# A change to a kernel

A Trainium2 kernel in raw Bass. Each change is traced through the code before it is run; then its result is given, and at the end why.

## The inputs

From the reference program:

~~~python
D_MODEL = 1024
BATCH = 1
SEQ = 512
DEPTH = 1
HG_HEADS = 8
HG_DK = 128
HG_DV = 128
HG_CHUNK = 64
RET_HEADS = 4
RET_DK = 256
RET_DV = 512
RET_CHUNK = 128
ROPE_BASE = 10000.0
PEER_HEADS = 8
PEER_NKEYS = 128
PEER_N_EXPERTS = PEER_NKEYS * PEER_NKEYS
PEER_QDIM = 256
PEER_HALF = PEER_QDIM // 2
PEER_TOPK = 16
PEER_BLOCK = 128
NORM_EPS = 1e-6
IN_SIZES = (HG_HEADS * HG_DK, HG_HEADS * HG_DK, HG_HEADS * HG_DV, HG_HEADS * HG_DV,
            RET_HEADS * RET_DK, RET_HEADS * RET_DK, RET_HEADS * RET_DV, RET_HEADS * RET_DV,
            D_MODEL, D_MODEL)
IN_WIDTH = (2 * HG_HEADS * HG_DK + 2 * HG_HEADS * HG_DV + 2 * RET_HEADS * RET_DK
            + 2 * RET_HEADS * RET_DV + 2 * D_MODEL)
CHUNK = 64
Q_BLOCK = 128
MIX = D_MODEL
W_LRU = MIX // 2
LRU_BLOCKS = 8
LRU_BW = W_LRU // LRU_BLOCKS
LRU_C = 8.0
CONV_A = 4
SB_HEADS = 4
SB_DH = MIX // 4 // SB_HEADS
SB_W = SB_HEADS * SB_DH
DF_HEADS = 4
DF_DV = MIX // 4 // DF_HEADS
DF_DQK = DF_DV // 2
CONV_FF = 3
def setup_inputs(seed=0):
    out = dict(first_inputs(seed))
    for name, value in second_inputs(seed + 1).items():
        if name != "x":
            out[name + "_2"] = value
    return out
def setup_inputs(seed=0):
    import zlib
    import numpy as np
    out = dict(_drawn_inputs(seed))
    spreads = {}
    factors = {'hg_norm_w': 3.133,
     'norm1_g_2': 3.236,
     'conv_a_b_2': 8.264,
     'b_rgate_2': 35.489,
     'b_igate_2': 33.208,
     'lam_k1_2': 8.0,
     'subln_g_2': 28.252,
     'norm2_g_2': 11.278,
     'conv_ff_b_2': 23.251,
     'final_g_2': 22.973}
    for name, (base, spread) in spreads.items():
        noise = np.random.default_rng([zlib.crc32(name.encode()), seed]).standard_normal(out[name].shape)
        drawn = base * np.exp(spread * noise) if base else spread * noise
        out[name] = __import__('jax').numpy.asarray(drawn.astype(out[name].dtype))
    for name, factor in factors.items():
        out[name] = (out[name] * factor).astype(out[name].dtype)
    return out
~~~

## The kernel

This version passes the check below. Parts that the changes do not touch are left out, as marked.

~~~python
import numpy as np
import concourse.bass as bass
from concourse import mybir
F32 = mybir.dt.float32
F32R = mybir.dt.float32r
U32 = mybir.dt.uint32
ACT = mybir.ActivationFunctionType
ALU = mybir.AluOpType
AX = mybir.AxisListType
P = 128
D = 1024
T = 512
KT = D // P
# ... lines 14 to 32 left out
DF_HEADS, DF_DV, DF_DQK = 4, 64, 32
# ... lines 34 to 60 left out
class Count:
# ... lines 62 to 66 left out
    def due(self, sem, n=1, back=0):
        self.base[sem.name] = self.base.get(sem.name, 0) + n
        value = least = self.base[sem.name] - back
        for reg, deltas, first in self.loops:
            step = deltas.get(sem.name, 0)
            if step:
                value = value + reg * step
                least += step * first
        assert least >= 0 or isinstance(value, int), sem.name
        return max(value, 0) if isinstance(value, int) else value
    def once(self, body, *args):
        before = dict(self.base)
        body(*args)
        self.delta = {s: v - before.get(s, 0) for s, v in self.base.items() if v != before.get(s, 0)}
# ... lines 81 to 93 left out
def build(nc, x, weights, vectors, tables, keys, lru_gates, out):
# ... lines 95 to 104 left out
    h_hi = place("h_hi", [P, KT, T], 32 * KB, F32R)
    h_lo = place("h_lo", [P, KT, T], 48 * KB, F32R)
    X0 = 64 * KB
    resid = place("resid", [P, KT, T], X0)
# ... lines 109 to 117 left out
    gains = place("gains", [P, 24], GAIN0)
# ... lines 119 to 214 left out
    bank = [nc.alloc_psum_tensor(f"bank{n}", [P, T], F32) for n in range(2)]
# ... lines 216 to 242 left out
    acc_read_act, acc_read_dve, tok_read = (sem(n) for n in (
        "acc_read_act", "acc_read_dve", "tok_read"))
    act_step, sq_done, root_done, bounds_exp, logf_done, head_ready = (sem(n) for n in (
        "act_step", "sq_done", "root_done", "bounds_exp", "logf_done", "head_ready"))
# ... lines 247 to 254 left out
    dve_step, eps_set, ones_set, h_ready, bounds_shifted, f_done = (sem(n) for n in (
        "dve_step", "eps_set", "ones_set", "h_ready", "bounds_shifted", "f_done"))
# ... lines 257 to 262 left out
    gains_ready, gains_root, plain_hi, sq_staged, sq_added, sum_done = (sem(n) for n in (
        "gains_ready", "gains_root", "plain_hi", "sq_staged", "sq_added", "sum_done"))
# ... lines 265 to 273 left out
    hot_ready, weighted, ew_ready, x_added, lam_abs = (sem(n) for n in (
        "hot_ready", "weighted", "ew_ready", "x_added", "lam_abs"))
# ... lines 276 to 280 left out
        "ff_silu", "ff_ready", "down_read", "final_done"))
    START, at = {}, 0
    for name, n in STREAM:
        START[name] = at
        at += n
    START["end"] = at
    ACT_READ, at = {}, 0
    for name, n in (("hf", 8), ("hq", 8), ("rqk", 16), ("gates", 16),
# ... lines 289 to 294 stand in the diff
    OUT_BANK = (5, 0, 1, 2, 3, 4, 2, 3)
    DF_SPREAD_BANK = (7, 4)
    MIXED = {0: 1, 1: 2, 2: 3, 6: 4, 3: 5, 7: 6}
    def recurrence_bank(n):
        return (bank[0], bank[1]) if n % 2 else (bank[6], bank[7])
    def first_logits_bank(h, j):
        return bank[j % 2 if h else 2 + j % 2]
    def one(t, i):
# ... lines 303 to 307 left out
    def f32(t):
        return t.bitcast(F32)
# ... lines 310 to 312 left out
    def _(sp):
# ... lines 314 to 323 left out
        def opening(i):
            for s in range(RAW):
                sp.dma_start(resid[:, 2 * s:2 * s + 2, :], x[:, 2 * s:2 * s + 2, :]).then_inc(x_part[s], 16)
# ... lines 327 to 383 left out
    def _(pool):
# ... lines 385 to 387 left out
        def split(slot, held=2):
# ... lines 389 to 393 left out
            nc.gpsimd.tensor_tensor(w_lo[:, pair, :], w_raw[:, slot, :], f32(w_hi[:, pair, :]), ALU.subtract).then_inc(split_done, 1)
# ... lines 395 to 429 left out
        def held_split(p):
# ... lines 431 to 440 left out
            nc.gpsimd.tensor_tensor(lo[:], w_raw[:, slot, :], f32(hi[:]), ALU.subtract).then_inc(split_done, 1)
# ... lines 442 to 452 left out
        for j in range(0, KT, 2):
            pool.wait_ge(last_squared, j + 2)
            nc.gpsimd.tensor_tensor(last_sq[:, j, :], last_sq[:, j, :], last_sq[:, j + 1, :], ALU.add).then_inc(sq_paired, 1)
        pool.wait_ge(rstd_f_ready, 2)
        for k in range(5, KT):
            pool.wait_ge(last_gained, k + 1)
            nc.gpsimd.tensor_tensor(final[:, k, :], resid[:, k, :], rstd[:], ALU.mult).then_inc(final_pool, 1)
    @block.tensor
    def _(pe):
        c = Count(pe, pe_passed)
        mm = nc.tensor.matmul
        def settle():
            pe.wait_ge(acc_read_act, c.due(acc_read_act, 0))
# ... lines 466 to 471 left out
        def tile_fm(p, rhs_hi, rhs_lo, acc, first=True, last=True):
            pe.wait_ge(split_done, c.due(split_done))
            for k in range(KT):
                col = slice(k * P, (k + 1) * P)
                ins = three(acc, w_hi[:, p, col], w_lo[:, p, col], rhs_hi[:, k, :], rhs_lo[:, k, :],
                            first and k == 0, last and k == KT - 1)
            ins.then_inc(tile_done, 1)
        def tiles_fm(n, rhs_hi, rhs_lo, read):
            def two(i):
                for p in range(2):
                    pe.wait_ge(read, c.due(read, 1, back=2))
                    tile_fm(p, rhs_hi, rhs_lo, bank[p][:])
            c.repeat(n // 2, two)
# ... lines 485 to 492 stand in the diff
                mm(acc, w_hi[:, 0, col], h_hi[:, k, :], start=k == 0, stop=False)
                mm(acc, w_lo[:, 0, col], h_hi[:, k, :], start=False, stop=False)
            for k in range(KT):
                pe.wait_ge(h_ready, c.due(h_ready))
                ins = mm(acc, w_hi[:, 0, k * P:(k + 1) * P], h_lo[:, k, :], start=False, stop=k == KT - 1)
            ins.then_inc(tile_done, 1)
        def last_plain(p, acc):
            pe.wait_ge(split_done, c.due(split_done))
            for k in range(KT):
                col = slice(k * P, (k + 1) * P)
                ins = three(acc, w_hi[:, p, col], w_lo[:, p, col], h_hi[:, k, :], h_lo[:, k, :], k == 0, k == KT - 1)
                if k < KT - 1:
                    ins.then_inc(part_free, 1)
            ins.then_inc(tile_done, 1)
        def first_normed(p, acc):
            pe.wait_ge(split_done, c.due(split_done))
            for k in range(KT):
                col = slice(k * P, (k + 1) * P)
                pe.wait_ge(h_ready, c.due(h_ready))
                ins = three(acc, w_hi[:, p, col], w_lo[:, p, col], h_hi[:, k, :], h_lo[:, k, :], k == 0, k == KT - 1)
            ins.then_inc(tile_done, 1)
# ... lines 514 to 527 stand in the diff
                    last_plain(u % 2, acc)
# ... lines 529 to 536 stand in the diff
                late_sum()
            for p in range(2):
                pe.wait_ge(plain_read, before + 1 + max(u for u in range(plain) if PLAIN_BANK[u] == p))
                if p == 0:
                    first_normed(p, bank[p][:])
                else:
                    tile_fm(p, h_hi, h_lo, bank[p][:])
            c.due(read, 2)
            pe.wait_ge(plain_read, before + plain)
            if n > plain + 2:
                tiles_fm(n - plain - 2, h_hi, h_lo, read)
        def group_tm(between=None, at=2, fresh=False, between_at=2):
            for j in range(4):
# ... lines 550 to 552 left out
                for k2 in range(2):
                    k = 2 * j + k2
                    col = slice(k2 * 512, k2 * 512 + 512)
                    for tt in range(TT):
# ... lines 557 to 560 left out
                        mm(o, h_hi[:, k, tok], w_hi[:, j % 2, col], start=k == 0, stop=False)
                        mm(o, h_hi[:, k, tok], w_lo[:, j % 2, col], start=False, stop=False)
                        ins = mm(o, h_lo[:, k, tok], w_hi[:, j % 2, col], start=False, stop=k == KT - 1)
                ins.then_inc(tile_done, 1)
        pe.wait_ge(ones_set, c.due(ones_set))
        fresh_fm(16, 4, 1, acc_read_act, also_read=4)
# ... lines 567 to 570 left out
        pe.wait_ge(acc_read_act, c.due(acc_read_act, 0))
        pe.wait_ge(tok_read, TT)
        def tile_part(p, acc, part):
            if part == 0:
                pe.wait_ge(acc_read_act, c.due(acc_read_act, 1, back=2))
                pe.wait_ge(split_done, c.due(split_done))
            for k in (2 * part, 2 * part + 1):
                col = slice(k * P, (k + 1) * P)
                ins = three(acc, w_hi[:, p, col], w_lo[:, p, col], h_hi[:, k, :], h_lo[:, k, :], k == 0, k == KT - 1)
# ... lines 580 to 631 left out
        def ret_head(i):
# ... lines 633 to 639 left out
            tiles_fm(2, h_hi, h_lo, acc_read_act)
# ... lines 641 to 648 left out
            for m in range(4):
                if m == 2:
                    tiles_fm(2, h_hi, h_lo, acc_read_act)
# ... lines 652 to 655 left out
        dense_fm(24, h_hi, h_lo, gated)
# ... lines 657 to 661 left out
        def ret_tile(half, acc):
            pe.wait_ge(split_done, c.due(split_done))
            for k in range(KT):
                col = slice(k * P, (k + 1) * P)
                ins = three(acc, w_hi[:, half, col], w_lo[:, half, col], or_hi[:, k % TT, 2 * half + k // TT, :], or_lo[:, half * KT + k, :],
# ... lines 667 to 693 left out
        pe.wait_ge(acc_read_dve, c.due(acc_read_dve, 0, back=1))
        fresh_fm(16, 4, 0, acc_read_act)
# ... lines 696 to 703 left out
        pe.wait_ge(score_read, c.due(score_read, 0, back=4))
# ... lines 705 to 719 left out
        tiles_fm(TURN_AT, h_hi, h_lo, acc_read_act)
        pe.wait_ge(score_read, c.due(score_read, 0))
        turn(0)
        tiles_fm(LEAD_TILES - TURN_AT, h_hi, h_lo, acc_read_act)
        its = LOT_BATCHES // HOTS
        for lot in range(TT * LOTS):
            def mixed(first=0, next_choices=0):
                gate_batches()
                for k in range(LOT_TILES[lot]):
                    p = (first + k) % 2
                    pe.wait_ge(acc_read_act, c.due(acc_read_act, 1, back=2))
                    tile_fm(p, h_hi, h_lo, bank[p][:])
# ... lines 732 to 739 left out
        tiles_fm(NKEYS - LEAD_TILES - LOT_BATCHES // HOTS * sum(LOT_TILES), h_hi, h_lo, acc_read_act)
        pe.wait_ge(gate_read, c.due(gate_read, 0))
        pe.wait_ge(acc_read_act, c.due(acc_read_act, 0))
# ... lines 743 to 750 left out
                            col = slice(e * 512 + m * P, e * 512 + m * P + P)
                            ins = three(bank[half * 4 + m][:], w_hi[:, half, col], w_lo[:, half, col],
                                        ew_hi[:, q * 2 + e, :], ew_lo[:, q * 2 + e, :],
                                        first and q == 0 and e == 0, last and q == 1 and e == 1)
                            if last and q == 1 and e == 1 and half == 1 and m < 3:
                                ins.then_inc(bank_summed, 1)
                    ins.then_inc(tile_done, 1)
        n = NKEYS // 4
# ... lines 759 to 765 stand in the diff
                pe.wait_ge(conv_done, 4 * n + 4)
            else:
                pe.wait_ge(lru_scanned, n - 1)
            gate_r, gate_i = recurrence_bank(n)
            mm(gate_r[:], lru_w[:, n, :], lru_y[n][:], start=True, stop=True)
            mm(gate_i[:], lru_w[:, 4 + n, :], lru_y[n][:], start=True, stop=True).then_inc(lru_gate_done, 1)
        group_tm(lambda: [lru_gate(n) for n in range(2)], between_at=1)
        for n in range(2, LRU_TILES):
# ... lines 774 to 789 left out
        def sb_tails(h, j):
# ... lines 791 to 797 left out
            acc = bank[j % 2]
            for j2 in range(j, TT):
                ins = mm(acc[:, (j2 - j) * P:T - j * P], t_("later") if j2 == j else ones[:], sbw[:, j2, 0:T - j2 * P],
# ... lines 801 to 820 left out
        def df_turn(h, i):
# ... lines 822 to 824 left out
            else:
                pe.wait_ge(acc_read_act, LATE + 2)
# ... lines 827 to 853 left out
        def late_part(n, parts):
            acc = bank[4 if n == 1 else 5]
            for part in parts:
                if part == 0:
                    if n < 2:
                        pe.wait_ge(tok_read, c.due(tok_read, 0, back=n))
                    else:
                        pe.wait_ge(acc_read_act, LATE + (1 if n == 2 else n))
                    pe.wait_ge(split_done, c.due(split_done))
                for k in (2 * part, 2 * part + 1):
                    col = slice(k * P, (k + 1) * P)
                    ins = three(acc[:], w_hi[:, n % 2, col], w_lo[:, n % 2, col], h_hi[:, k, :], h_lo[:, k, :],
# ... lines 866 to 910 left out
        pe.wait_ge(acc_read_act, LATE + 6)
# ... lines 912 to 931 left out
        def out_part(n, k, first=False):
            acc = bank[OUT_BANK[n]]
# ... lines 934 to 941 left out
            return three(acc[:], hi[:, col], lo[:, col], mix_hi[:, k, :], mix_lo[:, k, :], first, k == KT - 1)
        h = 2
        df_sums(0)
        pe.wait_ge(acc_read_act, LATE + 8)
# ... lines 946 to 1016 left out
        pe.wait_ge(acc_read_dve, c.due(acc_read_dve, 0, back=1))
# ... lines 1018 to 1031 left out
        pe.wait_ge(ff_ready, c.due(ff_ready, 0, back=1))
        pe.wait_ge(acc_read_act, c.due(acc_read_act, 0))
        pe.wait_ge(acc_read_dve, c.due(acc_read_dve, 0, back=2))
# ... lines 1035 to 1056 left out
    def _(act):
        c = Count(act, act_passed)
        fn = nc.scalar.activation
# ... lines 1060 to 1062 left out
        def evac(n, where, func=ACT.Copy, scale=1.0, first=0):
            def two(i):
                for p in range(2):
                    act.wait_ge(tile_done, c.due(tile_done))
                    fn_at(one(where, i * 2 + (first + p)), bank[p][:], func, scale=scale).then_inc(acc_read_act, 1)
            c.repeat(n // 2, two)
        def evac_tm(groups, where):
            def group(g):
                act.wait_ge(tile_done, c.due(tile_done, 4))
                for tt in range(TT):
                    fn_at(where[:, tt, bass.ds(g * 512, 512)], bank[2 + tt][:], ACT.Copy).then_inc(tok_read, 1)
                    act.wait_ge(tok_read, c.due(tok_read))
            c.repeat(groups, group)
        def squares(k, scale=1.0, at=2):
            act.wait_ge(sq_added, c.due(sq_added, 1, back=2))
            fn(bank[at + k % 2][:], resid[:, k, :], ACT.Square, scale=scale).then_inc(sq_staged, 1)
        def plain_part(k, gain):
            fn(h_hi[:, k, :], resid[:, k, :], ACT.Copy, scale=gain).then_inc(plain_hi, 1)
        def root(least):
            act.wait_ge(sum_done, c.due(sum_done))
            fn(bank[7][:], bank[7][:], ACT.Sqrt, scale=1.0 / D, bias=least).then_inc(root_done, 1)
            act.wait_ge(rstd_ready, c.due(rstd_ready))
            fn(bank[7][:], rstd[:], ACT.Copy).then_inc(rstd_spread, 1)
        def norm_parts(plain):
            for k in range(KT):
# ... lines 1088 to 1090 left out
                else:
                    act.wait_ge(tile_done, c.due(tile_done, plain))
                fn(h_hi[:, k, :], bank[2 + k % 3][:], ACT.Copy).then_inc(norm_hi, 1)
        def root_table():
            fn(tiny[:, 63:64], eps[:], ACT.Sqrt).then_inc(act_step, 1)
            act.wait_ge(act_step, c.due(act_step))
# ... lines 1097 to 1099 left out
        for k in range(KT):
            if k % 2 == 0:
                act.wait_ge(x_part[k // 2], 16)
            plain_part(k, v("norm_mix", k))
            squares(k)
        act.wait_ge(gains_ready, c.due(gains_ready, 2))
        fn(gains[:, 8:16], gains[:, 8:16], ACT.Sqrt).then_inc(gains_root, 1)
# ... lines 1107 to 1111 left out
        for u in range(4):
            act.wait_ge(plain_read, c.due(plain_read))
            fn(hk[:, u, :], hk[:, u, :], ACT.Sigmoid).then_inc(acc_read_act, 1)
        evac(4, hk, ACT.Sigmoid, first=4)
        evac(2, hq_, ACT.Copy, HG_DK ** -0.5)
        act.wait_ge(f_done, c.due(f_done))
        fn(hb[:], hb[:], ACT.Ln).then_inc(logf_done, 1)
        evac(6, hq_, ACT.Copy, HG_DK ** -0.5, first=2)
        def head_copies(i, p):
            fn_at(head_k[p][:], one(hk, i), ACT.Copy).then_inc(head_ready, 1)
            fn_at(head_v[p][:], hv[:, :, bass.ds(i * 128, 128)], ACT.Copy).then_inc(head_ready, 1)
# ... lines 1123 to 1131 left out
        def head_out(i):
            act.wait_ge(o_done, c.due(o_done))
            fn_at(one(hq_, i), bank[6][:], ACT.Copy).then_inc(o_read, 1)
            c.due(o_read)
        def hgrn_head(i, p, first=False, last=False):
            for l in range(1, len(LEVELS)):
                if l == 4:
                    act.wait_ge(o_read, c.due(o_read, 0))
                    fn_at(bank[6][:], one(hb, i), ACT.Copy).then_inc(head_ready, 1)
                act.wait_ge(lev_diff, c.due(lev_diff, 2))
                fn(level_decay(l), level_decay(l), ACT.Exp).then_inc(lev_exp, 1)
                if l == 2:
                    act.wait_ge(far_done, c.due(far_done))
                    fn(att[:, 128:512], bank[4][:, 0:384], ACT.Copy).then_inc(att_far, 1)
                    fn(att[:, 768:1024], bank[5][:, 0:256], ACT.Copy).then_inc(att_far, 1)
                    fn(att[:, 1408:1536], bank[5][:, 256:384], ACT.Copy).then_inc(att_far, 1)
# ... lines 1148 to 1151 left out
                if l == 5 and not last:
                    fn_at(bank[7][:], one(hq_, i + 1), ACT.Copy).then_inc(head_ready, 1)
                if l == 6:
                    act.wait_ge(tile_done, c.due(tile_done))
                    fn_at(one(rq, i), bank[0][:], ACT.Copy).then_inc(acc_read_act, 1)
# ... lines 1157 to 1159 left out
            fn_at(one(rk, i), bank[1][:], ACT.Copy, scale=RET_DK ** -0.5).then_inc(acc_read_act, 1)
# ... lines 1161 to 1163 left out
        fn(head_k[0][:], hk[:, 0, :], ACT.Copy).then_inc(head_ready, 1)
# ... lines 1165 to 1167 left out
        fn(head_v[0][:], hv[:, :, 0:128], ACT.Copy).then_inc(head_ready, 1)
        act.wait_ge(tile_done, c.due(tile_done, 4))
        for tt in range(TT):
            fn(hv[:, tt, 512:1024], bank[(6 + tt) % 8][:], ACT.Copy).then_inc(tok_read, 1)
# ... lines 1172 to 1179 left out
        def values(g):
            for p in range(2):
                fn_at(sq[:, p, :], one(hq_, g * 2 + p), ACT.Square).then_inc(sq_done, 1)
            for p in range(2):
                act.wait_ge(sq_used, c.due(sq_used))
                act.wait_ge(normed, c.due(normed, 1, back=2))
                fn(tmp[:, p, :], bank[6 + p][:], ACT.Sqrt, scale=1.0 / 128, bias=eps[:]).then_inc(root_done, 1)
            act.wait_ge(tile_done, c.due(tile_done, 4))
            for tt in range(TT):
                fn_at(rv[:, tt, bass.ds(g * 512, 512)], bank[2 + tt][:], ACT.Copy).then_inc(tok_read, 1)
        c.repeat(RET_HEADS, values)
        def gate_tiles(i, where):
            for p in range(2):
                act.wait_ge(tile_done, c.due(tile_done))
                fn_at(one(where, i * 2 + p), bank[p][:], ACT.Sigmoid).then_inc(acc_read_act, 1)
        def ret_head(i):
            act.wait_ge(tok_read, RET_HEADS * TT + 2 * TT)
            act.wait_ge(ret_o_read, c.due(ret_o_read, 0))
            fn_at(rvh[:], rv[:, :, bass.ds(i * RET_DV, RET_DV)], ACT.Copy).then_inc(rvh_ready, 1)
# ... lines 1199 to 1202 left out
            for m in range(4):
                if m < 2:
                    act.wait_ge(ret_o_done, c.due(ret_o_done))
                    fn_at(rv[:, m, bass.ds(i * RET_DV, T)], bank[4 + m % 2][:], ACT.Copy).then_inc(ret_o_read, 1)
                    act.wait_ge(ret_o_read, c.due(ret_o_read))
                    fn_at(sq[:, m % 2, :], rv[:, m, bass.ds(i * RET_DV, T)], ACT.Square).then_inc(sq_done, 1)
                else:
                    act.wait_ge(ret_o_done, c.due(ret_o_done))
                    fn_at(rv[:, m, bass.ds(i * RET_DV, T)], bank[4 + m % 2][:], ACT.Copy).then_inc(ret_o_read, 1)
# ... lines 1212 to 1217 left out
            fn(tmp[:, 0, :], bank[6][:], ACT.Sqrt, scale=1.0 / RET_DV, bias=eps[:]).then_inc(root_done, 1)
        c.repeat(RET_HEADS, ret_head)
        def gate(p, hi):
# ... lines 1221 to 1223 left out
            fn_at(hi, bank[p][:], ACT.Copy).then_inc(gate_hi, 1)
# ... lines 1225 to 1233 left out
        for n in range(4):
            act.dma_start(resid[:, 2 * n:2 * n + 2, :], x[:, 2 * n:2 * n + 2, :]).then_inc(x_again[n], 16)
        def merge(i):
            for p in range(2):
                n = i * 2 + p
                act.wait_ge(merge_summed, c.due(merge_summed))
                fn_at(one(m_hi, n), bank[p][:], ACT.Copy).then_inc(merge_hi, 1)
# ... lines 1241 to 1246 left out
        for k in range(KT):
            act.wait_ge(acc_read_dve, c.due(acc_read_dve))
            plain_part(k, v("norm_ffn", k))
# ... lines 1250 to 1261 left out
        for tt in range(TT):
            act.wait_ge(score_done, c.due(score_done))
            for n in range(4):
                fn(scores[:, tt, n * 4:n * 4 + 4, :].rearrange("p a n -> p (a n)"), score_bank(tt, n)[:], ACT.Copy).then_inc(score_read, 1)
# ... lines 1266 to 1268 left out
        def key_act(e, p):
            act.wait_ge(tile_done, c.due(tile_done))
            act.wait_ge(act_spilled[p], c.due(act_spilled[p], 16, back=16))
            fn(act_out_s[:, p, :], bank[p][:], ACT.Gelu_apprx_tanh).then_inc(acc_read_act, 1)
            act.wait_ge(acc_read_act, c.due(acc_read_act))
# ... lines 1274 to 1276 left out
        def gate_batches(lot, i):
            p = HOTS - 1
            first = (lot % LOTS) * STAGED_TOKENS + (i * HOTS + p) * TOKENS_PER_BATCH
            for t in range(TOKENS_PER_BATCH):
                fn_at(hot2[:, p, t, :], t_("iota128"), ACT.Abs, scale=-1.0,
# ... lines 1282 to 1284 left out
            fn_at(hot2[:, p], hot2[:, p], ACT.Relu, scale=-1.0, bias=ones[:, 0:1]).then_inc(last_hot, 1)
            for p in range(HOTS):
                act.wait_ge(batch_done, c.due(batch_done))
                t0 = (i * HOTS + p) * TOKENS_PER_BATCH
                fn_at(stage[:, :, bass.ds(t0, TOKENS_PER_BATCH)].rearrange("p k t -> p t k"),
                      bank[2 + p][:].rearrange("p (t k) -> p t k", k=NKEYS), ACT.Copy).then_inc(gate_read, 1)
        c.base[acc_read_act.name] = ACT_READ["experts"]
# ... lines 1292 to 1316 left out
        key_acts(key, NKEYS - key)
        def second_layer(i):
            for q in range(2):
                act.wait_ge(tile_done, c.due(tile_done, 2, back=4))
                for e in range(2):
                    act.wait_ge(weighted, c.due(weighted))
                    fn(ew_hi[:, q * 2 + e, :], expert_w[:, q * 2 + e, :], ACT.Copy).then_inc(ew_hi_ready, 1)
        act.wait_ge(gates_out, c.due(gates_out, 0))
        c.repeat(NKEYS // 4, second_layer)
        act.wait_ge(gains_root, c.due(gains_root))
# ... lines 1327 to 1336 stand in the diff
        for k in range(KT):
            squares(k)
        norm_parts(6)
        act.wait_ge(sum_done, c.due(sum_done))
        fn(tmp[:, 0, :], bank[6][:], ACT.Sqrt, scale=1.0 / D, bias=eps[:]).then_inc(root_done, 1)
        def conv_scaled(n):
            fn(bank[CONV_BANK[n]][:], in2[:, n, :], ACT.Identity, scale=v("conv_a_w", 12 + n), bias=v("conv_a_b", n)).then_inc(conv_begun, 1)
        def normed_tile(p, to, scale):
            act.wait_ge(tile_done, c.due(tile_done))
            fn(in2[:, to, :], bank[p][:], ACT.Copy, scale=scale).then_inc(acc_read_act, 1)
            act.wait_ge(acc_read_act, c.due(acc_read_act))
        act.wait_ge(plain_read, c.due(plain_read, 6, back=2))
# ... lines 1349 to 1351 left out
        c.base[acc_read_act.name] = ACT_READ["in_2"]
# ... lines 1353 to 1361 left out
        def lru_decays_of(pair):
            for n in (2 * pair, 2 * pair + 1):
                lru_gates_of(n)
            for n in (2 * pair, 2 * pair + 1):
                act.wait_ge(lru_gate_read, 2 * n + 2)
                fn(lru_t[n % 2][:], lru_r[n % 2][:], ACT.Tanh, scale=tiny[:, 48 + n:49 + n]).then_inc(lru_decays, 1)
            for n in (2 * pair, 2 * pair + 1):
                fn(lru_a[n % 2][:], lru_r[n % 2][:], ACT.Exp, scale=tiny[:, 52 + n:53 + n]).then_inc(lru_decays, 1)
# ... lines 1370 to 1376 left out
        def sb_absolute(h):
            act.wait_ge(sb_z_read, TT * h + TT)
            for j in range(TT):
                N = T - j * P
                fn(sbt[:, j, 0:N], sbz[h % 2][:, j, 0:N], ACT.Abs).then_inc(act_step, 1)
            c.due(act_step, TT)
        def sb_exponentials():
            act.wait_ge(act_step, c.due(act_step, 0))
            for j in range(TT):
                N = T - j * P
                fn(sbt[:, j, 0:N], sbt[:, j, 0:N], ACT.Exp, scale=-1.0).then_inc(act_step, 1)
            c.due(act_step, TT)
        def sb_logarithms():
            act.wait_ge(act_step, c.due(act_step, 0))
# ... lines 1391 to 1397 left out
        def df_exps(h, i):
# ... lines 1399 to 1402 left out
            for q in range(2):
                total = 4 + 2 * (i % 2) + q
                fn(dfe[i % 2][:, q, 0:N], dfs[:, q, 0:N], ACT.Exp, scale=-1.0, bias=df_stat[:, q:q + 1],
                   accum_out=df_stat[:, total:total + 1]).then_inc(df_exp, 1)
        def df_turned(h, i):
# ... lines 1408 to 1411 left out
            fn(dfpt[:, 0:i + 1, i * P:i * P + P], bank[4][:, 0:N].rearrange("p (j n) -> p j n", n=P), ACT.Copy).then_inc(df_pt_read, 1)
        def df_squares(pair):
            act.wait_ge(df_o_done, 2 * pair + 2)
            fn(sq[:, pair, :], bank[7][:], ACT.Square).then_inc(sq_done, 1)
            fn(dfo[:, pair, :], bank[7][:], ACT.Copy).then_inc(df_o_read, 1)
        def late_tile(n):
            act.wait_ge(tile_done, c.due(tile_done))
            fn(ya[:, n, :] if n < 4 else in2[:, 1 + 2 * n, :], bank[4 if n == 1 else 5][:], ACT.Copy,
               scale=DF_DQK ** -0.5 if n == 6 else 1.0).then_inc(acc_read_act, 1)
        def branch_gelus():
            act.wait_ge(acc_read_act, ACT_READ["late_2"] + LRU_TILES)
            for n in range(LRU_TILES):
                fn(ya[:, n, :], ya[:, n, :], ACT.Gelu_apprx_tanh).then_inc(lru_gelu, 1)
        def df_root(pair):
            act.wait_ge(sq_used, c.due(sq_used))
            fn(df_rs[:, pair, :], bank[4][:, 0:2 * TT], ACT.Sqrt, scale=1.0 / DF_DV, bias=eps[:]).then_inc(root_done, 1)
# ... lines 1428 to 1477 left out
        for k in range(KT):
            act.wait_ge(acc_read_dve, c.due(acc_read_dve))
            plain_part(k, v("norm2", k))
            squares(k, at=6)
        root(eps[:])
        def conv_start(n, p, source):
            c.alone()
            fn(conv[:, p, :], source[:], ACT.Identity, scale=vec[:, bass.ds(n + (VEC["conv_ff_w"][0] + 4 * FF_TILES), 1)],
               bias=vec[:, bass.ds(n + VEC["conv_ff_b"][0], 1)]).then_inc(conv_begun, 1)
        def ff_rest(i):
# ... lines 1488 to 1490 left out
            fn_at(one(ff_hi, i), act_g[:, 1, :], ACT.Copy).then_inc(ff_hi_done, 1)
# ... lines 1492 to 1508 left out
        for k in range(KT):
            act.wait_ge(down_read, c.due(down_read))
            fn(last_sq[:, k, :], resid[:, k, :], ACT.Square).then_inc(last_squared, 1)
        def gained(k):
            fn(bank[k + 1][:] if k < 5 else resid[:, k, :], resid[:, k, :], ACT.Copy, scale=v("final2", k)).then_inc(last_gained, 1)
# ... lines 1514 to 1516 left out
        fn(bank[0][:], bank[0][:], ACT.Sqrt, scale=1.0 / D, bias=eps[:]).then_inc(root_done, 1)
# ... lines 1518 to 1520 left out
    def _(dve):
        c = Count(dve, dve_passed)
        ve = nc.vector
        tt_ = ve.tensor_tensor
        ts = ve.tensor_scalar
        stt = ve.scalar_tensor_tensor
        def pair(hi, lo, value, done):
            ve.tensor_copy(hi, value).then_inc(dve_step, 1)
            dve.wait_ge(dve_step, c.due(dve_step))
            tt_(lo, value, f32(hi), ALU.subtract).then_inc(done, 1)
            dve.wait_ge(done, c.due(done))
        def square_added(k, slot=0, at=2):
            dve.wait_ge(sq_staged, c.due(sq_staged))
            if k:
                tt_(sq[:, slot, :], sq[:, slot, :], bank[at + k % 2][:], ALU.add).then_inc(sq_added, 1)
# ... lines 1536 to 1538 left out
        def plain_low(k, gain):
            dve.wait_ge(plain_hi, c.due(plain_hi))
            stt(h_lo[:, k, :], resid[:, k, :], gain, f32(h_hi[:, k, :]), ALU.mult, ALU.subtract).then_inc(h_ready, 1)
        def normed_parts(gain, plain, where, between=None):
# ... lines 1543 to 1548 left out
            def scale(k):
                stt(bank[2 + k % 3][:], resid[:, k, :], gain(k), bank[7][:], ALU.mult, ALU.mult).then_inc(norm_scaled, 1)
            for u in range(plain - 2):
# ... lines 1552 to 1555 left out
            for k in range(3):
                scale(k)
            evict(plain - 2)
            dve.wait_ge(h_ready, c.due(h_ready, KT))
            for k in range(KT):
                dve.wait_ge(norm_hi, c.due(norm_hi))
                tt_(h_lo[:, k, :], bank[2 + k % 3][:], f32(h_hi[:, k, :]), ALU.subtract).then_inc(h_ready, 1)
                dve.wait_ge(h_ready, c.due(h_ready))
# ... lines 1564 to 1568 left out
            dve.wait_ge(plain_read, c.due(plain_read, plain))
# ... lines 1570 to 1577 left out
        tt_(tiny[:, 0:8], b0, tiny[:, 16:24], ALU.subtract).then_inc(dve_step, 1)
        dve.wait_ge(dve_step, c.due(dve_step))
        tt_(tiny[:, 8:16], b1, tiny[:, 16:24], ALU.subtract).then_inc(bounds_shifted, 1)
# ... lines 1581 to 1584 left out
        tt_(gains[:, 8:16], v("final", 0, 8), v("final", 0, 8), ALU.mult).then_inc(dve_step, 1)
        dve.wait_ge(dve_step, c.due(dve_step))
        ts(gains[:, 8:16], gains[:, 8:16], EPS, None, ALU.add).then_inc(gains_ready, 1)
        ve.memset(gains[:, 16:17], EPS * EPS).then_inc(gains_ready, 1)
        tt_(gains[:, 0:8], v("final", 0, 8), v("norm1", 0, 8), ALU.mult).then_inc(dve_step, 1)
# ... lines 1590 to 1593 left out
        tt_(tiny[:, 16:24], tiny[:, 0:8], tiny[:, 8:16], ALU.add).then_inc(dve_step, 1)
# ... lines 1595 to 1723 left out
        def hg_norm(i):
            for p in range(2):
# ... lines 1726 to 1730 left out
                stt(one(hq_, n), one(hq_, n), gain, tmp[:, p, :], ALU.mult, ALU.mult).then_inc(normed, 1)
# ... lines 1732 to 1739 left out
        def gate(p, o, hi, lo):
# ... lines 1741 to 1745 left out
            tt_(lo, bank[p][:], f32(hi), ALU.subtract).then_inc(gated, 1)
# ... lines 1747 to 1765 left out
        def merge(i):
            for p in range(2):
# ... lines 1768 to 1771 left out
                tt_(bank[p][:], one(ga, n), bank[p][:], ALU.add).then_inc(merge_summed, 1)
                dve.wait_ge(merge_hi, c.due(merge_hi))
                c.alone()
                tt_(one(m_lo, n), bank[p][:], f32(one(m_hi, n)), ALU.subtract).then_inc(merged, 1)
                dve.wait_ge(merged, c.due(merged))
        c.repeat(4, merge)
        def to_residual(k, acc):
            dve.wait_ge(tile_done, c.due(tile_done))
            tt_(resid[:, k, :], resid[:, k, :], acc[:], ALU.add).then_inc(acc_read_dve, 1)
            dve.wait_ge(acc_read_dve, c.due(acc_read_dve))
        for k in range(KT):
# ... lines 1783 to 1785 left out
            plain_low(k, v("norm_ffn", k))
# ... lines 1787 to 1794 left out
        ts(z2, u, 2.0, None, ALU.add).then_inc(dve_step, 1)
# ... lines 1796 to 1802 left out
        ts(s, z2, 1.0 / 17, 1.0 / 15, ALU.mult, ALU.add).then_inc(dve_step, 1)
        dve.wait_ge(dve_step, c.due(dve_step))
        for odd in (13, 11, 9, 7, 5, 3, 1):
            tt_(s, s, z2, ALU.mult).then_inc(dve_step, 1)
            dve.wait_ge(dve_step, c.due(dve_step))
            ts(s, s, 1.0 / odd, None, ALU.add).then_inc(dve_step, 1)
# ... lines 1809 to 1813 left out
        stt(s, s, 2.0, u, ALU.mult, ALU.add).then_inc(dve_step, 1)
# ... lines 1815 to 1820 left out
        ve.tensor_reduce(tiny[:, 56:58], tmp[:, 0, 0:64].rearrange("p (a n) -> p a n", n=32), AX.X, ALU.add).then_inc(dve_step, 1)
# ... lines 1822 to 1845 left out
        def choose_halves(tt, first, end):
# ... lines 1847 to 1856 left out
            for first, rows, width, part in ((0, FULL_ROWS, TOPK, cand[:, :, 0:n]), (FULL_ROWS, TOPK - FULL_ROWS, SHORT, cand[:, :, n:CANDS])):
                shape = (P, PEER_HEADS, rows, width)
                tt_(part.rearrange("p h (a b) -> p h a b", b=width), by_half[:, 0, :, first:first + rows].unsqueeze(3).to_broadcast(shape),
                    by_half[:, 1, :, 0:width].unsqueeze(2).to_broadcast(shape), ALU.add).then_inc(dve_step, 1)
            dve.wait_ge(dve_step, c.due(dve_step, 3))
        def choose():
# ... lines 1863 to 1868 left out
            tt_(best_s[:], best_s[:], denom[:, 0, :].unsqueeze(2).to_broadcast((P, PEER_HEADS, TOPK)), ALU.subtract).then_inc(best_shifted, 1)
        def places(tt):
# ... lines 1871 to 1874 left out
            ts(place_f[:, 2, :], place_f[:, 2, :], -(FULL_ROWS * TOPK // SHORT - FULL_ROWS), None, ALU.add).then_inc(dve_step, 1)
            dve.wait_ge(dve_step, c.due(dve_step, 2))
            tt_(place_f[:, 2:4, :], place_f[:, 2:4, :], place_f[:, 0:2, :], ALU.subtract).then_inc(dve_step, 1)
# ... lines 1878 to 1880 left out
            tt_(places_of(tt), place_f[:, 0:2, :], place_f[:, 2:4, :], ALU.add).then_inc(dve_step, 1)
            dve.wait_ge(dve_step, c.due(dve_step))
        def picked(tt, n):
# ... lines 1884 to 1890 left out
            ve.tensor_reduce(chosen[:, n, :], p3, AX.X, ALU.add).then_inc(dve_step, 1)
            dve.wait_ge(dve_step, c.due(dve_step))
        def chosen_gates():
            dve.wait_ge(best_exp, c.due(best_exp))
            ve.tensor_reduce(denom[:, 0, :], best_s[:], AX.X, ALU.add).then_inc(dve_step, 1)
# ... lines 1896 to 1945 left out
        def second_layer(i):
            for s in range(KEY_SLOTS):
                dve.wait_ge(act_landed[s], c.due(act_landed[s], 16))
                dve.wait_ge(gate_in[s], c.due(gate_in[s], 16))
                tt_(expert_w[:, s, :], act_in[:, s, :], g_in[:, s, :], ALU.mult).then_inc(weighted, 1)
            dve.wait_ge(weighted, c.due(weighted, KEY_SLOTS))
            for s in range(KEY_SLOTS):
                dve.wait_ge(ew_hi_ready, c.due(ew_hi_ready))
                tt_(ew_lo[:, s, :], expert_w[:, s, :], f32(ew_hi[:, s, :]), ALU.subtract).then_inc(ew_ready, 1)
# ... lines 1955 to 1976 stand in the diff
        def lru_conv(n):
            xa, y, part = in2[:, n, :], lru_y[n], bank[CONV_BANK[n]]
            dve.wait_ge(conv_begun, c.due(conv_begun))
            for back in (3, 2):
                stt(part[:, back:T], xa[:, 0:T - back], v("conv_a_w", (3 - back) * 4 + n), part[:, back:T], ALU.mult, ALU.add).then_inc(dve_step, 1)
                dve.wait_ge(dve_step, c.due(dve_step))
            stt(y[:, 1:T], xa[:, 0:T - 1], v("conv_a_w", 8 + n), part[:, 1:T], ALU.mult, ALU.add).then_inc(conv_done, 1)
            ve.tensor_copy(y[:, 0:1], part[:, 0:1]).then_inc(conv_done, 1)
# ... lines 1985 to 1990 left out
        def lru_states(pair):
# ... lines 1992 to 1996 left out
            for n in both:
                var = recurrence_bank(n)[0]
                dve.wait_ge(lru_decays, 6 * pair + 5 + n % 2)
                stt(var[:], var[:], 1.0, lru_t[n % 2][:], ALU.add, ALU.mult).then_inc(lru_var, 1)
            dve.wait_ge(dve_step, c.due(dve_step, 2))
            for n in both:
# ... lines 2003 to 2006 left out
                ve.tensor_tensor_scan(lru_h[:, n, :], lru_a[n % 2][:], u[:], 0.0, ALU.mult, ALU.add).then_inc(lru_scanned, 1)
            dve.wait_ge(lru_scanned, 2 * pair + 2)
        def lru_out(n):
# ... lines 2010 to 2015 left out
            tt_(mix_lo[:, n, :], h, f32(mix_hi[:, n, :]), ALU.subtract).then_inc(mixed_ready, 1)
# ... lines 2017 to 2019 left out
        tt_(tiny[:, 60:61], tiny[:, 58:59], tiny[:, 59:60], ALU.subtract).then_inc(dve_step, 1)
        dve.wait_ge(dve_step, c.due(dve_step))
        ts(tiny[:, 60:61], tiny[:, 60:61], LAM_INIT, -1.0, ALU.add, ALU.mult).then_inc(dve_step, 1)
# ... lines 2023 to 2029 left out
        def sb_softplus(h):
# ... lines 2031 to 2034 left out
            for j in range(TT):
                N = T - j * P
                dve.wait_ge(sb_ln, TT * h + j + 1)
                stt(sbw[:, j, 0:N], z[:, j, 0:N], 0.0, sbt[:, j, 0:N], ALU.max, ALU.add).then_inc(dve_step, 1)
            dve.wait_ge(dve_step, c.due(dve_step, TT))
        def sb_logs(h):
            z = sbz[h % 2]
            for j in range(TT):
                N = T - j * P
                tt_(z[:, j, 0:N], z[:, j, 0:N], sbw[:, j, 0:N], ALU.subtract).then_inc(dve_step, 1)
# ... lines 2045 to 2047 left out
        def sb_tails(h, js):
            z = sbz[h % 2]
            for j in js:
                N = T - j * P
                dve.wait_ge(sb_tail_done, TT * h + j + 1)
                tt_(z[:, j, 0:N], z[:, j, 0:N], bank[j % 2][:, 0:N], ALU.subtract).then_inc(sb_tail_read, 1)
# ... lines 2054 to 2056 left out
        def sb_out(pair_):
# ... lines 2058 to 2060 left out
            tt_(mix_lo[:, 4 + pair_, :], bank[6][:], f32(mix_hi[:, 4 + pair_, :]), ALU.subtract).then_inc(sb_o_read, 1)
        stat = [df_stat[:, k:k + 1] for k in range(16)]
        def df_logits(h, i):
# ... lines 2064 to 2068 left out
            stt(dfs[:, :, 0:N], distance[:, T - N:T].unsqueeze(1).to_broadcast((P, 2, N)), slope, df_banks[:, :, 0:N],
                ALU.mult, ALU.subtract).then_inc(df_s_read, 1)
            dve.wait_ge(df_s_read, TT * h + i + 1)
            ve.tensor_reduce(df_stat[:, 0:2], dfs[:, :, 0:N], AX.X, ALU.min).then_inc(df_max, 1)
        def df_maps(h, i):
# ... lines 2074 to 2083 left out
            stt(dfp[:, 0:N], e[:, 1, 0:N], stat[10], dfp[:, 0:N], ALU.mult, ALU.add).then_inc(df_p_ready, 1)
        def rescaled(ks):
            for k in ks:
                stt(resid[:, k, :], resid[:, k, :], v("final", k), rstd[:], ALU.mult, ALU.mult).then_inc(dve_step, 1)
# ... lines 2088 to 2091 left out
        def df_normed(pair_):
# ... lines 2093 to 2095 left out
            stt(o, o, tiny[:, 61:62], bank[DF_SPREAD_BANK[pair_]][:], ALU.mult, ALU.mult).then_inc(dve_step, 1)
# ... lines 2097 to 2158 left out
        for k in range(KT):
            to_residual(k, bank[OUT_BANK[k]])
            plain_low(k, v("norm2", k))
            square_added(k, at=6)
        def ff_pair(i, first):
            for p in range(2):
# ... lines 2165 to 2168 left out
                stt(y[:, 1:T], bank[UP_RING[first + p]][:, 0:T - 1], w[1], y[:, 1:T], ALU.mult, ALU.add).then_inc(dve_step, 1)
                dve.wait_ge(dve_step, c.due(dve_step))
                stt(y[:, 2:T], bank[UP_RING[first + p]][:, 0:T - 2], w[0], y[:, 2:T], ALU.mult, ALU.add).then_inc(acc_read_dve, 1)
# ... lines 2172 to 2176 left out
            tt_(one(ff_lo, i), act_g[:, 1, :], f32(one(ff_hi, i)), ALU.subtract).then_inc(ff_ready, 1)
# ... lines 2178 to 2186 left out
        dve.wait_ge(tile_done, c.due(tile_done, FF_TILES, back=1))
        for n in range(KT):
# ... lines 2189 to 2192 left out
            tt_(resid[:, n, :], resid[:, n, :], bank[n][:], ALU.add).then_inc(down_read, 1)
# ... lines 2194 to 2294 left out
~~~

## The check

Each version is built for the chip and then run in the instruction-level simulator with its race detector on. The run must end, and the outputs must be finite and agree with the reference within bounds. A version can fail by a data race, a semaphore race, a deadlock, NaN or inf, wrong values, a read of memory that it has not written, or a refusal by the build. The simulator fills memory that was never written with NaN and refuses most reads of bytes that still belong to an earlier tile. The race detector takes semaphore waits and drains, with what follows from them, as order. Queue order serves between TensorE's matmuls and transposes, except in the row-tile case below; on another engine it does not order a compute instruction's write after an earlier compute instruction's read, whatever the distance. It also counts as data races, when nothing orders them, two engines on one PSUM bank and 32-partition quadrant, reads included; two matmuls from different row tiles of one tiling mode into one bank and quadrant; and two Pool instructions in which different Q7 cores both read or both write the same 16 partitions, the cores being counted from each operand's start partition. A wait on an engine's compute instruction covers its earlier compute instructions. Most reads of SBUF or PSUM bytes last written under another tensor's name are refused, padding included.

## Change 1, to the kernel above

~~~diff
--- before.py
+++ after.py
@@ -289,6 +289,7 @@
                     ("peer_q", 12), ("experts", NKEYS), ("in_2", 2), ("late_2", 8)):
         ACT_READ[name] = at
         at += n
+    LOWS = 2 * 2 * KT
     ROOTS = 1 + 2 * RET_HEADS + RET_HEADS + 1 + 2
     PLAIN_2 = (0, 1, 2, 3, 8, 10)
     CONV_BANK = (7, 6, 0, 1)
@@ -485,8 +486,11 @@
         def dense_fm(n, rhs_hi, rhs_lo, read):
             settle()
             tiles_fm(n, rhs_hi, rhs_lo, read)
-        def first_plain(acc):
+        def first_plain(acc, in_banks):
             pe.wait_ge(split_done, c.due(split_done))
+            if in_banks:
+                pe.wait_ge(h_ready, c.due(h_ready, 0) + 1)
+                pe.wait_ge(plain_hi, c.due(plain_hi, 0) + 2)
             for k in range(KT):
                 col = slice(k * P, (k + 1) * P)
                 pe.wait_ge(plain_hi, c.due(plain_hi))
@@ -514,14 +518,14 @@
         def sum_up(slot=0, at=7):
             pe.wait_ge(sq_added, c.due(sq_added, KT))
             mm(bank[at][:], ones[:], sq[:, slot, :], start=True, stop=True).then_inc(sum_done, 1)
-        def plain_fm(plain, sum_after):
+        def plain_fm(plain, sum_after, in_banks=False):
             before = c.due(plain_read, plain) - plain
             for u in range(plain):
                 acc = bank[PLAIN_BANK[u]][:]
                 if u >= 4:
                     pe.wait_ge(plain_read, before + u - 3)
                 if u == 0:
-                    first_plain(acc)
+                    first_plain(acc, in_banks)
                 elif u < plain - 1:
                     tile_fm(u % 2, h_hi, h_lo, acc)
                 else:
@@ -529,8 +533,8 @@
                 if u == sum_after:
                     sum_up()
             return before
-        def fresh_fm(n, plain, sum_after, read, also_read=0, late_sum=None):
-            before = plain_fm(plain, sum_after)
+        def fresh_fm(n, plain, sum_after, read, also_read=0, late_sum=None, in_banks=False):
+            before = plain_fm(plain, sum_after, in_banks)
             c.due(read, also_read)
             if late_sum:
                 pe.wait_ge(plain_read, before + 4)
@@ -759,7 +763,7 @@
         c.once(second_layer, True, False)
         c.loop(1, n - 1, lambda i: second_layer(False, False))
         c.once(second_layer, False, True)
-        fresh_fm(8, 6, 2, acc_read_act, late_sum=lambda: sum_up(1, 6))
+        fresh_fm(8, 6, 2, acc_read_act, late_sum=lambda: sum_up(1, 6), in_banks=True)
         pe.wait_ge(masks_keys_lru_in, 64)
         def lru_gate(n):
             if n < 2:
@@ -1327,10 +1331,13 @@
         root_table()
         for k in range(KT):
             act.wait_ge(x_added, c.due(x_added))
-            plain_part(k, gains[:, k:k + 1])
+            fn(h_hi[:, k, :], bank[k][:], ACT.Copy, scale=gains[:, k:k + 1]).then_inc(plain_hi, 1)
+            fn(resid[:, k, :], bank[k][:], ACT.Copy).then_inc(act_step, 1)
+        act.wait_ge(act_step, c.due(act_step, KT))
         act.wait_ge(tile_done, c.due(tile_done, 0))
         act.dma_start(lru_w[:], lru_gates).then_inc(masks_keys_lru_in, 16)
         act.dma_start(distance[:], tables[:, TAB["distance"][0]:TAB["distance"][0] + T]).then_inc(cos_distance_in, 16)
+        act.wait_ge(h_ready, LOWS + 4)
         for k in range(KT):
             squares(k, gains[:, 8 + k:9 + k])
         root(gains[:, 16:17])
@@ -1955,22 +1962,25 @@
             dve.wait_ge(ew_ready, c.due(ew_ready, KEY_SLOTS))
         c.repeat(NKEYS // KEY_SLOTS, second_layer)
         def sweep_added(k):
-            tt_(resid[:, k, :], resid[:, k, :], bank[k][:], ALU.add).then_inc(x_added, 1)
+            tt_(bank[k][:], resid[:, k, :], bank[k][:], ALU.add).then_inc(x_added, 1)
+        def sweep_low(k):
             dve.wait_ge(x_added, c.due(x_added))
+            dve.wait_ge(plain_hi, c.due(plain_hi))
+            stt(h_lo[:, k, :], bank[k][:], gains[:, k:k + 1], f32(h_hi[:, k, :]), ALU.mult, ALU.subtract).then_inc(h_ready, 1)
         c.base[tile_done.name] = START["in_2"] - 1
         dve.wait_ge(tile_done, c.due(tile_done, 0))
         for k in range(4):
             sweep_added(k)
-        for k in range(4):
-            plain_low(k, gains[:, k:k + 1])
+            if k:
+                sweep_low(k - 1)
         for k in range(4, KT):
             if k < KT - 1:
                 dve.wait_ge(bank_summed, c.due(bank_summed))
             else:
                 dve.wait_ge(tile_done, c.due(tile_done))
             sweep_added(k)
-        for k in range(4, KT):
-            plain_low(k, gains[:, k:k + 1])
+            sweep_low(k - 1)
+        sweep_low(KT - 1)
         for k in range(KT):
             square_added(k)
         normed_parts(lambda k: gains[:, k:k + 1], 6, lambda u: in2[:, PLAIN_2[u], :], lambda: [square_added(k, 1) for k in range(KT)])
~~~

### Trace

1. The diff, hunk by hunk.
- Hunk 1 adds `LOWS = 2 * 2 * KT` = 32, a count on `h_ready`.
- Hunks 2 to 5: `first_plain` gains `in_banks`, two waits on `h_ready` and `plain_hi`; the flag is passed down and set only in the `fresh_fm(8, 6, 2, ...)` call after the second expert layer.
- Hunk 6 (ScalarE): `h_hi[:, k, :]` is copied from `bank[k]`; a second copy writes `resid[:, k, :]` from `bank[k]` and increments `act_step`; a wait on `act_step`; a wait `h_ready >= LOWS + 4` before the `squares`.
- Hunk 7 (VectorE): `sweep_added` writes `bank[k]` in place of `resid`; `sweep_low` reads `bank[k]` and writes `h_lo`; the two are interleaved with a lag of one.

2. Operands. `tt_(bank[k][:], resid, bank[k][:])` has one PSUM tensor input and an fp32 PSUM output, both allowed. The `stt` in `sweep_low` has one PSUM tensor (`bank[k]`), a pointer scalar in SBUF and `f32(h_hi)` in SBUF. The ScalarE copies read fp32 PSUM and write SBUF. No new buffer is placed, so space does not move. All operands are legal.

3. The constant `LOWS`. Each earlier norm increments `h_ready` KT times in `plain_low` and KT times in `normed_parts` (`tt_(h_lo[:, k, :], bank[2 + k % 3][:], ...).then_inc(h_ready, 1)`). Two norms come before this one (`norm_mix`, `norm_ffn`), giving 2 × 16 = 32, equal to `LOWS`. So `sweep_low(k)` raises `h_ready` to 33 + k, and `LOWS + 4` = 36 is `sweep_low(3)`. `plain_hi` stands at 16 before the sweep, and the `h_hi` copy of tile k raises it to 17 + k. The VectorE calls for the first norm are left out; the count rests on the printed function bodies.

4. VectorE counts. Old code per k: one `c.due(x_added)`, one `c.due(plain_hi)`, one `h_ready` increment. New code: `sweep_low` runs for k-1 = 0, 1, 2 in the first loop, 3 to 6 in the second, and 7 at the end, eight calls with the same three items each. The order is add 0, add 1, low 0, add 2, low 1, ..., add 7, low 6, low 7. The counts agree with the old totals.

5. Deadlock question. `sweep_low(0)` needs `plain_hi >= 17`, from ScalarE's first copy, which needs `x_added` from add 0, already issued. `sweep_low(3)` comes after add 4, which needs `bank_summed`, raised by the last second-layer matmuls that precede `first_plain` on TensorE. `first_plain` needs `h_ready >= 33` and `plain_hi >= 18`, both reachable without later TensorE work. ScalarE's `h_ready >= 36` needs low 3, which needs `plain_hi >= 20`, raised before that wait. No cycle forms.

6. Does VectorE's read of `bank[k]` in `sweep_low(k)` meet ScalarE on the same bank? ScalarE, trip k:
`fn(h_hi[:, k, :], bank[k][:], ...).then_inc(plain_hi, 1)`
`fn(resid[:, k, :], bank[k][:], ACT.Copy).then_inc(act_step, 1)`
VectorE, `sweep_low(k)`:
`dve.wait_ge(x_added, ...)`, `dve.wait_ge(plain_hi, c.due(plain_hi))`, then `stt(h_lo[:, k, :], bank[k][:], ...)`.
Trip 0: the wait is `plain_hi >= 17`. That covers the `h_hi` copy of tile 0 and earlier ScalarE instructions. The `resid` copy of tile 0 is the next instruction, so it is not covered; it increments `act_step`, on which VectorE does not wait. In the other direction, ScalarE waits only `x_added >= base + 1` before the pair, and add 0 precedes low 0, so the `resid` copy is not ordered after low 0 either. Both read all 128 partitions of `bank[0]`.

7. The same at other trips. Trip 3: low 3 waits `plain_hi >= 20`, the `h_hi` copy of tile 3; the `resid` copy of tile 3 follows it, reading `bank[3]`. Trip 7: low 7 waits `plain_hi >= 24`; the `resid` copy of tile 7 reads `bank[7]` after it. The lag of one on VectorE changes only the issue order: the wait value in `sweep_low(k)` is 17 + k, not 18 + k, which would have been the first ScalarE increment to cover the `resid` copy of tile k. Add k+1 waits on `tile_done` or `bank_summed`, TensorE semaphores that say nothing of ScalarE's progress in this loop. The Trainium skill, PSUM — Partial Sum Buffer, states that a ScalarE read with a VectorE read of one bank and quadrant collides, and the check counts two engines on one bank and quadrant as a race, reads included. Finding: eight unordered ScalarE/VectorE pairs, the first on `bank[0]`.

8. TensorE's `first_plain`. The new waits are `h_ready >= 33` (low 0 finished with `bank[0]`) and `plain_hi >= 18` (the `h_hi` copy of tile 1, which covers the `resid` copy of tile 0). These free `bank[0]`, and only that bank. The definition of `PLAIN_BANK` is left out. Later plain tiles follow the last loop of `first_plain`, which waits `h_ready` up to 40 and `plain_hi` up to 24, so banks 0 to 6 are free of both readers by then.

9. `bank[7]` and `sum_up`. `sum_up()` waits for KT `sq_added` increments, each after a `sq_staged` from `squares`, which ScalarE issues after `act.wait_ge(act_step, c.due(act_step, KT))`. That covers the `resid` copy from `bank[7]`, and `square_added` follows low 7 on VectorE, so the `sq_added` wait covers that read too.

10. `squares` writes `bank[2 + k % 2]`, banks 2 and 3. VectorE's last reads there are low 2 and low 3, covered by `act.wait_ge(h_ready, LOWS + 4)` = 36. ScalarE's own reads of those banks, and its writes of `resid` that `squares` reads, are covered by the `act_step` wait.

11. `resid`. ScalarE's write of `resid[:, k, :]` follows VectorE's read in add k through `act.wait_ge(x_added, ...)`. VectorE's later reads in `scale` come after `square_added`, whose `sq_staged` wait follows the `act_step` wait. The removed wait inside `sweep_added` moved into `sweep_low`, where it orders VectorE's write of `bank[k]` before its own read. The values are unchanged: `resid + bank[k]` feeds the same three results.

12. Weighing. The build has nothing to refuse, the counts match and no cycle exists. The pair in steps 6 and 7 has no semaphore path in either direction on any schedule, and it is met on trip 0 of the sweep, before `first_plain` runs. The forecast is a data race, a PSUM conflict on `bank[0]` between ScalarE's `resid` copy and VectorE's `stt` in `sweep_low(0)`.

Verdict before the run: it fails with a data race (chance of passing: 4 in 100).

### Result

The version failed with a data race.

~~~text
PsumBankConflict: PSUM bank conflict (core 0): DVE READ(bank0) and the earlier Activation READ(bank0) both use PSUM bank 0, partitions 0-31, and nothing orders them: the earlier instruction is Activation instruction #1140 and engine DVE is only synchronized with Activation instructions through #1139.
Prior Instruction I-13477 : ACT Activation out=[dt.float32@resid_54_set:[[4096, 128], [1, 512]]] in=[dt.float32@bank0_set:[[512, 128], [1, 512]], 0, 1, 0] func=ActivationFunctionType.Copy  update:S[act_step]++1
Current Instruction I-16958 : DVE TensorScalarPtr wait:S[plain_hi]>=17 out=[dt.float32r@h_lo_53_set:[[4096, 128], [1, 512]]] in=[dt.float32@bank0_set:[[512, 128], [1, 512]], dt.float32@gains_62_set:[[24, 128], [1, 1]], dt.float32@h_hi_52_set:[[4096, 128], [1, 512]]] op0=AluOpType.mult reverse0=False op1=AluOpType.subtract reverse1=False apply_transpose=False is_tensor_scalar_addr=False is_scalar_tensor_tensor=True is_tensor_tensor_scan=False negate_second_output=False  update:S[h_ready]++1
~~~

## Trying a fix

Steps 6 and 7 found this: Activation #1140 is the `resid` copy from `bank[0]`, one past #1139, the `h_hi` copy that `plain_hi >= 17` covers. Issuing the `resid` copy first puts both reads under that wait, for all eight tiles.

~~~diff
--- before.py
+++ after.py
@@ -1332,6 +1332,6 @@
         for k in range(KT):
             act.wait_ge(x_added, c.due(x_added))
+            fn(resid[:, k, :], bank[k][:], ACT.Copy).then_inc(act_step, 1)
             fn(h_hi[:, k, :], bank[k][:], ACT.Copy, scale=gains[:, k:k + 1]).then_inc(plain_hi, 1)
-            fn(resid[:, k, :], bank[k][:], ACT.Copy).then_inc(act_step, 1)
         act.wait_ge(act_step, c.due(act_step, KT))
         act.wait_ge(tile_done, c.due(tile_done, 0))
~~~

The wait `plain_hi >= 17 + k` now covers both ScalarE reads of `bank[k]`, and no count changes. The `act_step` wait no longer covers the last `h_hi` read of `bank[7]`, but `first_plain` waits `plain_hi >= 24` before `sum_up` writes that bank. The reads of banks 2 and 3 stay covered before `squares`. VectorE's read of `bank[4]` reaches `scale` through TensorE's sum. The left-out lines and `PLAIN_BANK` are the remaining risk. Chance of passing: 87 in 100.

The patched version passed the check.

The run confirms that with the `resid` copy issued first the eight bank pairs are ordered; the patched version was not run on a chip. The patch cures the fault with the change kept. It gives up the overlap of the `resid` copy of tile k with `sweep_low(k)`, and each `h_hi` copy now stands behind one more ScalarE copy. TensorE's `+ 2` could now be `+ 1` as far as `bank[0]` goes. That was not run.

## Why change 1 failed

The deciding rule comes from the Trainium skill, PSUM — Partial Sum Buffer: two engines on one bank and quadrant collide, reads included. A wait on a compute instruction's increment covers that instruction and the compute instructions before it on its engine, not the next one. Before the change `plain_low` read `resid` in SBUF and ScalarE did not read these banks here, so no such pair existed.

A chip could be harmed: VectorE's wait is met when the `h_hi` copy completes, and the `resid` copy is the next instruction in ScalarE's queue; the skill reports status 1004 and wrong read data for such overlap (not run).

The trace in hindsight. Step 6 decided it, and step 7 extended it to the other trips by count; the message reports only the first pair. Step 7 has slips that leave its finding standing: adds 1 to 3 have no wait of their own and no add follows add 7, the first increment to cover the `resid` copy is its own on `act_step`, and 18 + k names a later `plain_hi` increment of this sweep only for tiles 0 to 6. The wait in the message confirms step 3's base of 16 for `plain_hi`. The base of 32 for `h_ready` rested on left-out norm calls; the patched version passed with `LOWS + 4` in place, which agrees with it but does not test it closely.

Step 8 rested on the left-out `PLAIN_BANK`. `first_plain` itself was closed only if its bank is 0, which the pass of the patched version makes likely. Step 5 rested partly on left-out TensorE lines, and the patched version ran to its end.

To carry over. When a change leaves a value in a PSUM bank for both ScalarE and VectorE to read, list every access of each engine to that bank in the quadrants that both use, and check that the semaphore the other engine waits on is raised by the last of them, as in the repair, or by a later compute instruction or drain of that engine, or that each later access waits for the other engine's access. An instruction added after the incrementing one is outside the wait.
